# Order of the sample-row q and k projections in the second prompt block, and an earlier start for the cached-key dot products

A Trainium2 kernel in Tile, reviewed for correctness before it was run.

## The reference

~~~python
import math, functools
import jax, jax.numpy as jnp
from jax import lax
import numpy as np
D_MODEL = 1024
BATCH = 1
SEQ = 2048
DEPTH = 1
DEC_BATCH = 8
DEC_SEQ = 8
PAST_LEN = 4096
PAGE_SIZE = 128
D_MIX = D_MODEL
HD_A = 64
H_A = (D_MIX // 2) // HD_A
D_A = H_A * HD_A
H_B = 4
DV_B = (D_MIX - D_A) // H_B
DK_B = DV_B // 2
D_B = H_B * DV_B
GATE_RANK = 16
GATE_TAU = 16.0
GLA_CHUNK = 64
DILATED = ((128, 1), (512, 4), (2048, 16))
MAX_WINDOW = 2048
BAND_BLOCK = 128
ROPE_THETA = 10000.0
EPS = 1e-6
SPLIT_SIZES = (D_A, D_A, D_A, H_B * DK_B, H_B * DK_B, D_B, GATE_RANK, D_A, D_B)
D_IN = sum(SPLIT_SIZES)
kernel_name = 'hymba_dilated_swa_gla_step'
def split_points():
    return [int(i) for i in np.cumsum(SPLIT_SIZES)[:-1]]
def rmsnorm(x, g):
    xf = x.astype(jnp.float32)
    y = xf * lax.rsqrt(jnp.mean(xf * xf, axis=-1, keepdims=True) + EPS)
    return (y * g.astype(jnp.float32)).astype(x.dtype)
def rope(x, pos):
    half = x.shape[-1] // 2
    inv_freq = ROPE_THETA ** (-jnp.arange(half, dtype=jnp.float32) / half)
    ang = pos.astype(jnp.float32)[:, None] * inv_freq[None, :]
    cos = jnp.cos(ang)[None, :, None, :]
    sin = jnp.sin(ang)[None, :, None, :]
    xf = x.astype(jnp.float32)
    x1, x2 = xf[..., :half], xf[..., half:]
    return jnp.concatenate([x1 * cos - x2 * sin, x2 * cos + x1 * sin], axis=-1).astype(x.dtype)
def softmax_attend(s, v, out_spec):
    m = jnp.max(s, axis=-1, keepdims=True)
    p = jnp.exp(s - m)
    den = jnp.sum(p, axis=-1)
    o = jnp.einsum(out_spec, p, v) / den[..., None]
    return o, m[..., 0] + jnp.log(den)
def dilated_branch_prompt(q, k, v, window, dil):
    B, S, H, hd = q.shape
    n_keys = window // dil + 1
    lm = S // dil
    nb = -(-lm // BAND_BLOCK)
    lp = nb * BAND_BLOCK
    def by_residue(a):
        a = a.reshape(B, lm, dil, H, hd).transpose(0, 2, 1, 3, 4)
        a = jnp.pad(a, ((0, 0), (0, 0), (0, lp - lm), (0, 0), (0, 0)))
        return a.reshape(B, dil, nb, BAND_BLOCK, H, hd)
    def with_prev(a):
        prev = jnp.concatenate([jnp.zeros_like(a[:, :, :1]), a[:, :, :-1]], axis=2)
        return jnp.concatenate([prev, a], axis=3)
    qr = by_residue(q)
    kk = with_prev(by_residue(k))
    vv = with_prev(by_residue(v))
    qi = jnp.arange(BAND_BLOCK)[:, None] + BAND_BLOCK
    ki = jnp.arange(2 * BAND_BLOCK)[None, :]
    dist = qi - ki
    key_m = (jnp.arange(nb)[:, None, None] - 1) * BAND_BLOCK + ki[None]
    valid = (dist >= 0) & (dist < n_keys) & (key_m >= 0)
    s = jnp.einsum('brnqhd,brnkhd->brnqhk', qr, kk) * (hd ** -0.5)
    s = jnp.where(valid[None, None, :, :, None, :], s, -jnp.inf)
    o, lse = softmax_attend(s, vv, 'brnqhk,brnkhd->brnqhd')
    o = o.reshape(B, dil, lp, H, hd)[:, :, :lm].transpose(0, 2, 1, 3, 4).reshape(B, S, H, hd)
    lse = lse.reshape(B, dil, lp, H)[:, :, :lm].transpose(0, 2, 1, 3).reshape(B, S, H)
    return o, lse
def dilated_branch_sample(q, k_buf, v_buf, window, dil):
    T = q.shape[1]
    W = k_buf.shape[1] - T
    hd = q.shape[-1]
    n_keys = window // dil + 1
    idx = W + jnp.arange(T)[:, None] - dil * jnp.arange(n_keys)[None, :]
    valid = idx >= 0
    idx = jnp.maximum(idx, 0)
    kg = k_buf[:, idx]
    vg = v_buf[:, idx]
    s = jnp.einsum('bthd,btnhd->bthn', q, kg) * (hd ** -0.5)
    s = jnp.where(valid[None, :, None, :], s, -jnp.inf)
    return softmax_attend(s, vg, 'bthn,btnhd->bthd')
def dilated_mixture(results):
    outs = jnp.stack([r[0] for r in results], axis=0)
    lses = jnp.stack([r[1] for r in results], axis=0)
    alpha = jax.nn.softmax(lses, axis=0)
    return jnp.einsum('gblh,gblhd->blhd', alpha, outs)
def attend_prompt(q, k, v):
    qf, kf, vf = (a.astype(jnp.float32) for a in (q, k, v))
    return dilated_mixture([dilated_branch_prompt(qf, kf, vf, w, d) for w, d in DILATED])
def attend_sample(k_past, v_past, q, k, v):
    qf = q.astype(jnp.float32)
    k_buf = jnp.concatenate([k_past.astype(jnp.float32), k.astype(jnp.float32)], axis=1)
    v_buf = jnp.concatenate([v_past.astype(jnp.float32), v.astype(jnp.float32)], axis=1)
    return dilated_mixture([dilated_branch_sample(qf, k_buf, v_buf, w, d) for w, d in DILATED])
def gla_chunked(q, k, v, log_a, s0):
    B, L, H, dk = q.shape
    dv = v.shape[-1]
    c = math.gcd(L, GLA_CHUNK)
    n = L // c
    def to_chunks(a):
        return a.astype(jnp.float32).reshape(B, n, c, H, a.shape[-1]).transpose(1, 0, 3, 2, 4)
    causal = jnp.tril(jnp.ones((c, c), dtype=bool))
    def step(state, xs):
        qc, kc, vc, gc = xs
        b = jnp.cumsum(gc, axis=2)
        diff = b[:, :, :, None, :] - b[:, :, None, :, :]
        decay = jnp.exp(jnp.where(causal[:, :, None], diff, -jnp.inf))
        scores = jnp.einsum('bhtk,bhsk,bhtsk->bhts', qc, kc, decay)
        o = (jnp.einsum('bhts,bhsv->bhtv', scores, vc)
             + jnp.einsum('bhtk,bhkv->bhtv', qc * jnp.exp(b), state))
        b_last = b[:, :, -1]
        state = (jnp.exp(b_last)[..., None] * state
                 + jnp.einsum('bhsk,bhsv->bhkv', kc * jnp.exp(b_last[:, :, None] - b), vc))
        return state, o
    s_fin, o = lax.scan(step, s0.astype(jnp.float32),
                        (to_chunks(q), to_chunks(k), to_chunks(v), to_chunks(log_a)))
    return o.transpose(1, 0, 3, 2, 4).reshape(B, L, H, dv), s_fin
def mixer_layer(x, pos, attend, s0, norm_w, w_in, w_gate_up, b_gate, q_norm_w, k_norm_w,
                gla_norm_w, w_out):
    B, L, _ = x.shape
    h = rmsnorm(x, norm_w)
    z = h @ w_in
    q, k, v, qb, kb, vb, g_lr, gate_a, gate_b = jnp.split(z, split_points(), axis=-1)
    heads = lambda a, nh: a.reshape(B, L, nh, -1)
    q = rope(rmsnorm(heads(q, H_A), q_norm_w), pos)
    k = rope(rmsnorm(heads(k, H_A), k_norm_w), pos)
    v = heads(v, H_A)
    o_a = attend(q, k, v)
    log_a = jax.nn.log_sigmoid((g_lr @ w_gate_up + b_gate).astype(jnp.float32)) / GATE_TAU
    o_b, s_fin = gla_chunked(heads(qb, H_B) * (DK_B ** -0.5), heads(kb, H_B), heads(vb, H_B),
                             heads(log_a, H_B), s0)
    o_b = rmsnorm(o_b, gla_norm_w)
    mixed = jnp.concatenate(
        [o_a.reshape(B, L, D_A) * jax.nn.silu(gate_a.astype(jnp.float32)),
         o_b.reshape(B, L, D_B) * jax.nn.silu(gate_b.astype(jnp.float32))], axis=-1)
    y = x + mixed.astype(x.dtype) @ w_out
    return y, k, v, s_fin
def setup_inputs(seed: int = 0) -> dict:
    key = jax.random.key(seed)
    ks = jax.random.split(key, 13)
    win = min(MAX_WINDOW, PAST_LEN)
    nrm = lambda kk, shape, scale: scale * jax.random.normal(kk, shape, dtype=jnp.float32)
    return {
        'x_prompt': nrm(ks[0], (BATCH, SEQ, D_MODEL), 1.0),
        'x_sample': nrm(ks[1], (DEC_BATCH, DEC_SEQ, D_MODEL), 1.0),
        'cache_k_win': nrm(ks[2], (DEPTH, DEC_BATCH, win, H_A, HD_A), 1.0),
        'cache_v_win': nrm(ks[3], (DEPTH, DEC_BATCH, win, H_A, HD_A), 1.0),
        'state_gla': nrm(ks[4], (DEPTH, DEC_BATCH, H_B, DK_B, DV_B), 1.0),
        'norm_w': 1.0 + nrm(ks[5], (DEPTH, D_MODEL), 0.02),
        'w_in': nrm(ks[6], (DEPTH, D_MODEL, D_IN), D_MODEL ** -0.5),
        'w_gate_up': nrm(ks[7], (DEPTH, GATE_RANK, H_B * DK_B), GATE_RANK ** -0.5),
        'b_gate': nrm(ks[8], (DEPTH, H_B * DK_B), 0.1),
        'q_norm_w': 1.0 + nrm(ks[9], (DEPTH, HD_A), 0.02),
        'k_norm_w': 1.0 + nrm(ks[10], (DEPTH, HD_A), 0.02),
        'gla_norm_w': 1.0 + nrm(ks[11], (DEPTH, DV_B), 0.02),
        'w_out': nrm(ks[12], (DEPTH, D_MIX, D_MODEL), D_MIX ** -0.5),
    }
def reference(x_prompt, x_sample, cache_k_win, cache_v_win, state_gla, norm_w, w_in, w_gate_up,
              b_gate, q_norm_w, k_norm_w, gla_norm_w, w_out):
    bp, sp, _ = x_prompt.shape
    bs, ts, _ = x_sample.shape
    pos_p = jnp.arange(sp)
    pos_s = PAST_LEN + jnp.arange(ts)
    keep_p = min(MAX_WINDOW, sp)
    hp, hs = x_prompt, x_sample
    kp_l, vp_l, sp_l, ks_l, vs_l, ss_l = [], [], [], [], [], []
    for layer in range(DEPTH):
        params = (norm_w[layer], w_in[layer], w_gate_up[layer], b_gate[layer], q_norm_w[layer],
                  k_norm_w[layer], gla_norm_w[layer], w_out[layer])
        s0 = jnp.zeros((bp, H_B, DK_B, DV_B), dtype=jnp.float32)
        hp, kp, vp, st_p = mixer_layer(hp, pos_p, attend_prompt, s0, *params)
        att_s = functools.partial(attend_sample, cache_k_win[layer], cache_v_win[layer])
        hs, kn, vn, st_s = mixer_layer(hs, pos_s, att_s, state_gla[layer], *params)
        kp_l.append(kp[:, sp - keep_p:])
        vp_l.append(vp[:, sp - keep_p:])
        sp_l.append(st_p.astype(state_gla.dtype))
        ks_l.append(kn)
        vs_l.append(vn)
        ss_l.append(st_s.astype(state_gla.dtype))
    return (hp, hs, jnp.stack(kp_l), jnp.stack(vp_l), jnp.stack(sp_l),
            jnp.stack(ks_l), jnp.stack(vs_l), jnp.stack(ss_l))
_drawn_inputs = setup_inputs
def setup_inputs(seed=0):
    import zlib
    import numpy as np
    out = dict(_drawn_inputs(seed))
    spreads = {}
    factors = {'q_norm_w': 62.511, 'gla_norm_w': 18.548}
    for name, (base, spread) in spreads.items():
        noise = np.random.default_rng([zlib.crc32(name.encode()), seed]).standard_normal(out[name].shape)
        drawn = base * np.exp(spread * noise) if base else spread * noise
        out[name] = __import__('jax').numpy.asarray(drawn.astype(out[name].dtype))
    for name, factor in factors.items():
        out[name] = (out[name] * factor).astype(out[name].dtype)
    return out
~~~

## The kernel before

This version passed the check below.

Parts that the change does not touch are left out, as marked.

~~~python
from contextlib import ExitStack
import concourse.bass as bass
import concourse.tile as tile
from concourse import mybir
from concourse._compat import with_exitstack
F32 = mybir.dt.float32
F32R = mybir.dt.float32r
F16 = mybir.dt.float16
BF16 = mybir.dt.bfloat16
I32 = mybir.dt.int32
AF = mybir.ActivationFunctionType
ALU = mybir.AluOpType
AX = mybir.AxisListType
PSUM = bass.MemoryType.PSUM
DRAM = bass.MemoryType.DRAM
P = 128
D = 1024
KT = D // P
NH = 8
HD = 64
S = 2048
NT = S // P
NS = 64
EPS = 1e-6
BIG = 3.0e38
LEVELS = [1, 2, 4, 8, 16, 32, 64]
H_SCALE = 2.0**10
W_SCALE = 2.0**14
Q_SCALE = 2.0**14
K_SCALE = 2.0**11
M_SCALE = 2.0**14
P_SCALE = 2.0**10
V_SCALE = 2.0**-20
BLOCKS = {
# ... lines 35 to 43 left out
def tile_hymba(ctx: ExitStack, tc: tile.TileContext, A: dict):
    nc = tc.nc
    PE, ACT, DVE, POOL, SP = nc.tensor, nc.scalar, nc.vector, nc.gpsimd, nc.sync
    ACT.preload_act_table_set("natural_log_exp_and_others")
    dram = ctx.enter_context(tc.tile_pool(name="dram", bufs=1, space=DRAM))
    def scratch(name, rows, cols):
        return dram.tile([rows, cols], F32, name=name)
    RT = S + NS
# ... lines 52 to 65 left out
    h_d = dram.tile([NT * P, 2 * KT * P], F16, name="h_d")
    kp_d = dram.tile([S, 2 * NH * HD], F16, name="kp_d")
    qp_d = dram.tile([S, 2 * NH * HD], F16, name="qp_d")
    vp_d = dram.tile([S, 2 * NH * HD], F16, name="vp_d")
# ... lines 70 to 79 left out
    cp = ctx.enter_context(tc.tile_pool(name="const", bufs=1))
    def const(name, shape, src, dt=F32, eng=None):
        t = cp.tile(shape, dt, name=name)
        (eng or SP).dma_start(t[:], src)
        return t
    ident = const("ident", [P, P], A["c_ident"])
    nw = const("nw", [P, KT], A["norm_w"][0].rearrange("(k p) -> p k", p=P))
    ident64 = cp.tile([P, 64], F32, name="ident64")
# ... lines 88 to 91 left out
    ones = cp.tile([P, 1], F32, name="ones")
    DVE.memset(ones[:], 1.0)
    ln_h = cp.tile([P, 1], F32, name="ln_h")
    DVE.memset(ln_h[:], 10 * 0.6931471805599453)
    def rsqrt(pool, out, ss, scale, n, w, tag, factor=1.0, eng=None):
        v = pool.tile([P, w], F32, name=f"rv_{tag}", tag=f"rv{w}")
        r = pool.tile([P, w], F32, name=f"rr_{tag}", tag=f"rr{w}")
        a = pool.tile([P, w], F32, name=f"ra_{tag}", tag=f"ra{w}")
        (eng or DVE).tensor_scalar(v[:n], ss, scale, EPS, ALU.mult, ALU.add)
        ACT.activation(r[:n], v[:n], AF.Ln)
        bias = {} if factor == 1.0 else {"bias": ln_h[:n]}
# ... lines 103 to 118 left out
    class gla_core:
        def __init__(self, pools, st, row0, n, C, levels, scan_m, mask, tagp, full=None, keep=None):
            self.keep = keep or (pools[1], 2)
            self.pools, self.st, self.row0, self.n, self.C = pools, st, row0, n, C
            self.levels, self.scan_m, self.mask, self.tagp = levels, scan_m, mask, tagp
            self.full, self.nch = full, n // C
        def load(self):
            gl = self.pools[0]
            row0, n, C, nch, tagp = self.row0, self.n, self.C, self.nch, self.tagp
            zqk = self.zqk = gl.tile([P, nch, 512], F32, name=f"zqk_{tagp}", tag="zqk")
            SP.dma_start(zqk[:C], zqk_d[row0 : row0 + n, :].rearrange("(c p) f -> p c f", p=C))
        def load_gates(self):
            gl = self.pools[0]
            row0, n, C, nch, tagp = self.row0, self.n, self.C, self.nch, self.tagp
            zg = self.zg = gl.tile([P, nch, 16], F32, name=f"zg_{tagp}", tag="zg")
            SP.dma_start(zg[:C], zg_d[row0 : row0 + n, :].rearrange("(c p) f -> p c f", p=C))
        def turn(self):
            gl, gt, ps_t, ps_s, ps_p = self.pools
            n, C, nch, tagp, zqk, zg = self.n, self.C, self.nch, self.tagp, self.zqk, self.zg
            prod = gt.tile([P, nch, 256], F32, name=f"prod_{tagp}", tag="gt", bufs=2)
            POOL.tensor_tensor(prod[:C], zqk[:C, :, 0:256], zqk[:C, :, 256:512], ALU.mult)
            dd = gt.tile([P, nch * 4], F32, name=f"dd_{tagp}", tag="dd")
# ... lines 141 to 144 left out
            Ac = self.Ac = keep.tile(
# ... lines 146 to 153 left out
            kq = keep.tile([P, 2, 2, n], F32, name=f"kq_{tagp}", tag="kqg", bufs=two)
            kT, qT = self.kT, self.qT = kq[:, 0], kq[:, 1]
            gT = keep.tile([17, n], F32, name=f"gT_{tagp}", tag="gT", bufs=two)
            POOL.memset(gT[:], 1.0)
            pg = ps_p.tile([P, 512], F32, name=f"pg_{tagp}", tag="PT")
# ... lines 159 to 161 left out
            for c in range(nch):
                pt = ps_p.tile([P, 512], F32, name=f"ptg_{tagp}_{c}", tag="PT")
# ... lines 164 to 173 left out
        def decay(self):
            gl, gt, ps_t, ps_s, ps_p = self.pools
            n, tagp, gT = self.n, self.tagp, self.gT
            u = ps_p.tile([P, 512], F32, name=f"u_{tagp}", tag="PT")
# ... lines 178 to 182 left out
            la = gt.tile([P, 2, n], F32, name=f"la_{tagp}", tag="gt", bufs=2)
# ... lines 184 to 189 left out
            b = self.b = keep.tile([P, 2, n], F32, name=f"b_{tagp}", tag="bg", bufs=two)
# ... lines 191 to 194 left out
            eb = self.eb = keep.tile([P, 2, n], F32, name=f"eb_{tagp}", tag="eb", bufs=two)
            ACT.activation(eb[:], b[:], AF.Exp, scale=1.0 / 16.0)
        def front(self, li):
            gt, st, n, B = self.pools[1], self.st, self.n, self.levels[li]
            halves = lambda f: f.rearrange("p (m two B) -> p m two B", two=2, B=B)
            M = n // B
            bv = halves(self.b[:].rearrange("p a c -> p (a c)"))
            D = gt.tile([P, 2 * n], F32, name=f"D_{self.tagp}_{B}", tag="D", bufs=2)
# ... lines 203 to 206 left out
            E = st["E"][li % 2]
# ... lines 208 to 224 left out
        def back(self, li):
# ... lines 226 to 228 left out
            sc = ps_s.tile([P, 512], F32, name=f"sc_{self.tagp}_{B}", tag="S")
# ... lines 230 to 258 left out
        def queries(self):
            qe = self.qe = self.keep[0].tile(
# ... lines 261 to 268 left out
        def decayed(self, seg):
            gt, n, tagp = self.pools[1], self.n, self.tagp
            m = 2 * n // seg
            kd = self.kd = gt.tile([P, 2, n], F32, name=f"kd_{tagp}", tag="gt", bufs=2)
# ... lines 273 to 279 left out
        def turned(self):
            gt, ps_t, C, nch, kd = self.keep[0], self.pools[2], self.C, self.nch, self.kd
            pt = ps_t.tile([P, 512], F32, name=f"ptk_{self.tagp}", tag="O")
# ... lines 283 to 286 left out
            kdt = self.kdt = gt.tile([P, nch, 256], F32, name=f"kdt_{self.tagp}", tag="kdt", bufs=1)
            DVE.tensor_copy(kdt[:C].rearrange("p c f -> p (c f)"), pt[:C, : nch * 256])
    def gla_out(gt, O, n, row0, tagp, ss):
        ob = gt.tile([P, 512], F32, name=f"ob_{tagp}", tag="ob", bufs=2)
        ACT.activation(ob[:n], O[:n], AF.Copy)
        SP.dma_start(ob_d[row0 : row0 + n, :], ob[:n])
        for h in range(4):
            jk = gt.tile([P, P], BF16, name=f"obq_{tagp}_{h}", tag="obq", bufs=2)
# ... lines 295 to 306 left out
    def chain(*gens):
        for g in gens:
            yield from g
    WAIT = object()
    def weave(*parts, until=()):
        until = list(until or parts)
        parts = list(parts)
        for p in parts:
# ... lines 315 to 325 left out
    W = S
    with ExitStack() as c1:
        ps_Y, ps_S, ps_P, ps_O = (
            c1.enter_context(tc.tile_pool(name=f"ps_{n}", bufs=2, space=PSUM)) for n in "YSPO"
        )
        kp = c1.enter_context(tc.tile_pool(name="p1c", bufs=1))
        sm = c1.enter_context(tc.tile_pool(name="sm", bufs=2))
        wp = c1.enter_context(tc.tile_pool(name="wp", bufs=3))
        c_in, c_dot, c_first, c_att, c_b3 = (ExitStack() for _ in range(5))
        def right(stack, name, bufs):
            return stack.enter_context(
                tc.tile_pool(name=name, bufs=bufs, side="right", reuse_waits="tile")
# ... lines 338 to 344 left out
        at1 = c_att.enter_context(tc.tile_pool(name="at1", bufs=1))
        sp = c_att.enter_context(tc.tile_pool(name="sp", bufs=3))
        ptp = c_att.enter_context(tc.tile_pool(name="ptp", bufs=3))
        op = c_att.enter_context(tc.tile_pool(name="op", bufs=7))
        ap_ = c_att.enter_context(tc.tile_pool(name="ap", bufs=2))
        vp = c_att.enter_context(tc.tile_pool(name="vp", bufs=11))
        def const1(name, shape, src, dt=F32):
            t = kp.tile(shape, dt, name=name)
# ... lines 353 to 367 left out
        def attend(tag, nh, nb, scores, mask, vf, nmf, denf, OT, pre=None, post=None, neg=-1.0):
            w = nb * P
            t = {}
            def qk():
                s_ps = ps_S.tile([P, 512], F32, name=f"s_{tag}", tag="S")
                s = t["s"] = sp.tile([P, 512], F32, name=f"p_{tag}", tag="s")
                for i in range(nh):
                    prods = scores(i)
                    for n, (q, k) in enumerate(prods):
# ... lines 377 to 379 left out
                        )
                    if nh == 2 or i % 2:
                        yield
                for i in range(nh):
# ... lines 384 to 390 left out
            def tr():
                p_ps = ps_P.tile([P, 512], F32, name=f"t_{tag}", tag="PT")
# ... lines 393 to 398 left out
                pt = t["pt"] = ptp.tile([P, 2, 512], F16, name=f"pt_{tag}", tag="pt")
# ... lines 400 to 402 left out
            def pv():
                for i in range(nh):
                    o_ = OT(i)
                    for n in range(2 * nb):
# ... lines 407 to 410 left out
                        )
                    if nh == 2 or i % 2:
                        yield
                if post:
                    post()
            return [pre, qk, tr, pv]
        def added(out, O):
            o4 = O.rearrange("p (h c d) -> p h c d", c=2, d=HD)
            split_[0] += 2
            l = ptp.tile([P, 4, HD], F32, name=f"ol_{split_[0]}", tag="ol", bufs=1)
# ... lines 421 to 423 left out
        early_ht = ap_.tile([P, 4, 2, D], F16, name="early_ht", tag="kk", bufs=1)
        def fetch(t):
            n = NS if t == "s" else P
            if t in (0, 1, 2, 3):
                if t % 2 == 0:
                    early.append(ap_.tile([P, 2, D], F32, name=f"x_{t}", tag="qq"))
                x = xs[t] = early[-1][:, t % 2]
            elif t == "s":
                x = xs[t] = xp.tile([P, D], F32, name=f"x_{t}", tag="ht", bufs=1)
            else:
                x = wr.tile([P, 2, 528], F32, name=f"x_{t}", tag="wr")[:, :, :512]
# ... lines 435 to 438 left out
        def prep(t):
# ... lines 440 to 445 left out
            if t == "s":
                hs = hps.tile([P, KT, 2 * NS], F16, name="hs")
                hi, lo = hs[:, :, 0:NS], hs[:, :, NS:]
            else:
                hl = hp.tile([P, 2, KT, n], F16, name=f"hl_{u}", tag="hl")
                hi, lo = hl[:, 0], hl[:, 1]
            ss = sm.tile([P, 1], F32, name=f"ss_{u}", tag="ss")
            jk = zp.tile([P, D], BF16, name=f"jk_{u}", tag="z1")
            ACT.activation(as_x(jk[:n]), x[:n], AF.Square, accum_out=ss[:n])
            rs = sm.tile([P, 1], F32, name=f"rs_{u}", tag="rs")
            rsqrt(sm, rs[:n], ss[:n], 1.0 / D, n, 1, f"x{u}", H_SCALE)
            if t != "s":
                if t < 4:
                    ht = early_ht[:, t]
                else:
                    ht = xp.tile([P, 2, D], F16, name=f"ht_{u}", tag="ht", bufs=1)[:]
# ... lines 462 to 472 left out
            for half in range(2):
                pt = ps_P.tile([P, 512], F32, name=f"ptx_{u}_{half}", tag="PT")
# ... lines 475 to 486 left out
        def reload(t):
            hl = hp.tile([P, 2, KT, P], F16, name=f"hr_{t}", tag="hl")
# ... lines 489 to 494 left out
        def spread_max(v, tag):
            pt = ps_P.tile([P, 512], F32, name=f"mx_{tag}", tag="PT")
            PE.transpose(pt[:1, 0:P], v, ident[:])
            m = sm.tile([1, 1], F32, name=f"mm_{tag}", tag="mm")
# ... lines 499 to 504 left out
        def load_w(name, between=(), behind=()):
# ... lines 506 to 510 left out
            mx = sm.tile([P, KT], F32, name=f"wm_{name}", tag="wm")
            for k in range(KT):
                if k % 2 == 0:
                    pair = wr.tile([P, 2, 528], F32, name=f"wr_{name}_{k}", tag="wr")
# ... lines 515 to 523 left out
            for k in range(KT):
# ... lines 525 to 528 left out
                else:
                    tag = {} if name in ("q", "k", "qkb") else {"bufs": 1}
                    jk = zp.tile(
# ... lines 532 to 541 left out
            m1 = sm.tile([P, 1], F32, name=f"w1_{name}", tag="w1")
            DVE.tensor_reduce(m1[:], mx[:], AX.X, ALU.max)
            pw = kp.tile([P, 1], F32, name=f"pw_{name}")
# ... lines 545 to 551 left out
            inv = kp.tile([P, 1], F32, name=f"wi_{name}")
            DVE.tensor_scalar(inv[:], pw[:], 1.0 / (W_SCALE * sh), None, ALU.mult)
            nws = sm.tile([P, KT], F32, name=f"ns_{name}", tag="ns")
            r = sm.tile([P, 1], F32, name=f"pr_{name}", tag="pr")
# ... lines 556 to 558 left out
            w = wp.tile([P, 2, KT, 528], F16, name=f"w_{name}", tag="w")
# ... lines 560 to 571 left out
        gmax = {n_: kp.tile([P, NT + 1], F32, name=f"gmax_{n_}") for n_ in "ab"}
        heads = {}
        def qk_take(nm_, i, g, z, inv, n, t, row0):
            if i == 0:
                zs = xp.tile([P, 2, 512], F32, name=f"zs_{nm_}_{t}", tag="zs", bufs=1)
                ss = sm.tile([P, 2 * NH], F32, name=f"qs_{nm_}_{t}", tag="qs")
                cs = sm.tile([P, 2, 64], F32, name=f"cs_{nm_}_{t}", tag="cs")
# ... lines 579 to 581 left out
            sq = zp.tile([P, 512], F32, name=f"sq_{nm_}_{t}", tag="z1")
# ... lines 583 to 589 left out
        def qk_post(names, n, t):
# ... lines 591 to 593 left out
            rs = sm.tile([P, 2 * NH], F32, name=f"qr_{tag}", tag="qr")
            rsqrt(sm, rs[:n, : g * NH], ss[:n, : g * NH], 1.0 / HD, n, g * NH, tag, eng=POOL)
            i0 = "qk".index(names[0])
            ct = sm.tile([P, 2, 2, 64], F32, name=f"ct_{tag}", tag="ct", bufs=1)
            POOL.tensor_tensor(
# ... lines 599 to 601 left out
            t1 = zp.tile([P, 2, 512], F32, name=f"t1_{tag}", tag="z3", bufs=1)
            t2 = zp.tile([P, 2, 512], F32, name=f"t2_{tag}", tag="z4", bufs=1)
# ... lines 604 to 624 left out
        def post(name, z, inv, n, t):
# ... lines 626 to 628 left out
            if name == "qkb":
                o = zp.tile([P, 512], F32, name=f"zq_{t}", tag="z1")
                ACT.activation(o[:n], z, AF.Copy, scale=inv[:n])
                SP.dma_start(zqk_d[rows, :], o[:n])
            elif name == "g0":
                o = zp.tile([P, 512], F32, name=f"zg0_{t}", tag="z1")
                ACT.activation(o[:n, :272], z, AF.Copy, scale=inv[:n])
                SP.dma_start(zg_d[rows, :], o[:n, 0:16])
                SP.dma_start(ga_d[rows, 0:256], o[:n, 16:272])
            elif name == "g1":
                o = zp.tile([P, 512], F32, name=f"zg1_{t}", tag="z1")
                ACT.activation(o[:n, :256], z, AF.Copy, scale=inv[:n])
                SP.dma_start(ga_d[rows, 256:512], o[:n, :256])
            elif name == "gb":
                o = zp.tile([P, 512], F32, name=f"zgb_{t}", tag="z2")
                ACT.activation(o[:n], z, AF.Copy, scale=inv[:n])
                SP.dma_start(gb_d[rows, :], o[:n])
            elif name == "vb":
                o = zp.tile([P, 512], F32, name=f"vbs_{t}", tag="z2")
                ACT.activation(o[:n], z, AF.Copy, scale=inv[:n])
                SP.dma_start(vb_d[rows, :], o[:n])
            elif name == "v":
                o = zp.tile([P, 512], F32, name=f"vs_{t}", tag="z2")
                ACT.activation(o[:n], z, AF.Copy, scale=inv[:n])
                SP.dma_start(vn_s if t == "s" else vw_p[rows, :], o[:n])
                if t == "s":
                    SP.dma_start(v_d[rows, :], o[:n])
                    return
                p_ = xp.tile([P, NH, 2, HD], F16, name=f"vp_{t}", tag="vp", bufs=1)
                h, l = p_[:, :, 0], p_[:, :, 1]
                src = z.rearrange("p (h d) -> p h d", h=NH)
                ACT.activation(h, src, AF.Copy, scale=V_SCALE)
                DVE.scalar_tensor_tensor(l, src, V_SCALE, h, ALU.mult, ALU.subtract)
                SP.dma_start(vp_d[rows, :], p_[:].rearrange("p h a d -> p (h a d)"))
            elif name in ("q", "k"):
                names = name if t in (0, 1, 2, 3) else "qk"
                if qk_take(name, names.index(name), len(names), z, inv, n, t, row0):
                    for nm_, o in qk_post(names, n, t).items():
                        qk_store(nm_, o, n, t, rows)
        def qk_store(nm_, o, n, t, rows):
            if nm_ == "k":
                SP.dma_start(kn_s if t == "s" else kw_p[rows, :], o[:n])
            if t == "s":
                if nm_ == "q":
                    ACT.activation(o[:n], o[:n], AF.Copy, scale=unq[:n])
                SP.dma_start((q_d if nm_ == "q" else k_d)[rows, :], o[:n])
                return
            p_ = xp.tile([P, NH, 2, HD], F16, name=f"{nm_}p_{t}", tag=f"{nm_}p", bufs=1)
            src = o.rearrange("p (h d) -> p h d", h=NH)
            h, l = p_[:, :, 0], p_[:, :, 1]
            if nm_ == "k":
                ACT.activation(h, src, AF.Copy, scale=scl["k"][:])
                DVE.scalar_tensor_tensor(l, src, scl["k"][:], h, ALU.mult, ALU.subtract)
            else:
                ACT.activation(h, src, AF.Copy)
                DVE.tensor_tensor(l, src, h, ALU.subtract)
            SP.dma_start(
                (qp_d if nm_ == "q" else kp_d)[rows, :], p_[:].rearrange("p h a d -> p (h a d)")
            )
        def sample_sum(acc, w, hs, c0, ncol):
            prods = [(part, k) for k in range(KT) for part in range(2)]
            for i, (part, k) in enumerate(prods):
                PE.matmul(
                    acc[:, :ncol], hs[:, k, :], w[:, part, k, c0 : c0 + ncol],
                    start=(i == 0), stop=(i == len(prods) - 1),
                )
            a = zp.tile([P, 2, 512], F32, name=f"za_{cnt[0]}", tag="z4", bufs=1)[:NS, 0]
# ... lines 696 to 707 left out
        def queries(m, pp):
            q = qs_[m, pp] = ap_.tile([P, 2, 4, 512], F16, name=f"qq_{m}_{pp}", tag="qq")
# ... lines 710 to 714 left out
        def unit(m, pp, br, x):
# ... lines 716 to 721 left out
            else:
                key, prev, dct, nb = (x, m), (x, m - 1), v2, (2 if m else 1)
                sel = sel_k = lambda ap: by4(ap, 512 * m, x)
            swap = nb == 2 and m % 2 == 0 and (br == 2 or x == 0)
            T = {}
            def pre():
# ... lines 728 to 738 left out
                vt = vp.tile(
# ... lines 740 to 747 left out
                T["o"] = op.tile([P, 4, 66], F32, name=f"o_{br}_{m}_{pp}_{x}", tag="o")
            def OT(i):
                if "O" not in T:
                    T["O"] = ps_O.tile([P, 512], F32, name=f"O_{br}_{m}_{pp}_{x}", tag="O")
# ... lines 752 to 781 left out
        def turned3(r):
            for nm_, src, nb in (("q", qp_d, 16), ("k", kp_d, 8)):
                t = b3.tile([P, nb, P], F16, name=f"T3_{nm_}_{r}", tag=f"T{nm_}")
                SP.dma_start_transpose(t[:, 0:8], by16(src, r))
                T3[r][nm_] = t
        def branch3(r):
            T = T3[r]
            def pre():
# ... lines 790 to 797 left out
                T["v"] = b3.tile([P, 1024], F16, name=f"v3_{r}", tag="v3")
                SP.dma_start(T["v"][:], by16(vp_d[:], r))
                for a in range(2):
                    T["o", a] = op.tile([P, 4, 66], F32, name=f"o3_{r}_{a}", tag="o")
            def OT(a, i):
                if ("O", a) not in T:
                    T["O", a] = ps_O.tile([P, 512], F32, name=f"O3_{r}_{a}", tag="O")
# ... lines 805 to 829 left out
        def dot(out, kt, qt, tag):
            sk = sk_state["pool"]
            pr = sk.tile([P, 512], F32, name=f"pr_{tag}", tag="pr", bufs=1)
# ... lines 833 to 840 left out
        def sample_keys(b, t):
            sk = sk_state["pool"]
            qt = sk_state["q", t] = sk.tile([P, 512], F32, name=f"qb_{b}_{t}", tag="qbc")
            SP.dma_start(qt[:], q_s[8 * b + t : 8 * b + t + 1, :].to_broadcast([P, 512]))
            k3 = sk_state["k3", t] = sk.tile([P, 512], F32, name=f"k3_{b}_{t}", tag="k3")
            SP.dma_start(k3[:], ck[b].rearrange("(m r) c -> r m c", r=16)[t])
            if t < 4:
                k2 = sk_state["k2", t] = sk.tile([P, 512], F32, name=f"k2_{b}_{t}", tag="k2")
                SP.dma_start(k2[:], ck[b, W - 512 : W, :].rearrange("(j r) c -> r j c", r=4)[t])
        def sample_scores(b, t):
            if t == 0:
                sk_state["sc"] = sk_state["pool"].tile(
# ... lines 853 to 859 left out
            if t == 7:
                keep_scores(b, sc)
        def scores_of(batches):
            todo = [(b, t) for b in batches for t in (0, 4, 1, 5, 2, 6, 3, 7)]
            def step(i):
# ... lines 865 to 869 left out
        nwa = kp.tile([P, KT], F32, name="nwa")
# ... lines 871 to 878 left out
        nwo = kp.tile([P, KT], F32, name="nwo")
# ... lines 880 to 882 left out
        m3w = at1.tile([P, 384], F32, name="m3w")
        SP.dma_start(m3w[:], A["c_m3"])
        m3c = at1.tile([P, 384], F32, name="m3c")
# ... lines 886 to 892 left out
        tabs = kp.tile([P, 2, 2, 64], F32, name="tabs")
        scl = {n_: kp.tile([P, 1], F32, name=f"scl_{n_}") for n_ in "qks"}
        for nm_, src in (("q", A["q_norm_w"]), ("k", A["k_norm_w"])):
            i = "qk".index(nm_)
            w = tabs[:, 0, i]
            SP.dma_start(w, src.to_broadcast([P, 64]))
# ... lines 899 to 916 left out
        unq = kp.tile([P, 1], F32, name="unq")
        DVE.reciprocal(unq[:], scl["q"][:])
        kk = ap_.tile([P, NH, 4, 2, P], F16, name="kk", tag="kk", bufs=1)
        from collections import deque
        work, side = deque(), deque()
        def pipeline():
            stage = [None] * 3
            def before(item):
                if item[0]:
                    f, item[0] = item[0], None
                    yield from f()
            while True:
                item = work.popleft() if work else None
# ... lines 930 to 932 left out
                if item:
                    yield from before(item)
                    yield from item[1]()
                if work:
                    yield from before(work[0])
                if stage[2]:
                    yield from stage[2][3]()
                if stage[0]:
                    yield from stage[0][2]()
                stage = [item] + stage[:2]
        pipe = pipeline()
# ... lines 944 to 946 left out
        def project(name, tiles):
# ... lines 948 to 950 left out
            for t in tiles:
# ... lines 952 to 954 left out
                for part, o0, nc_ in halves:
                    acc = ps_Y.tile([P, 512], F32, name=f"acc_{part}_{t}", tag="Y")
# ... lines 957 to 964 left out
                            for i, (a_, p_) in enumerate(((hi, 0), (hi, 1), (lo, 0))):
                                PE.matmul(
                                    z, a_[:, k, :], w[:, p_, k, cols],
                                    start=(k == 0 and i == 0), stop=(k == KT - 1 and i == 2),
                                )
                            if k < KT - 1:
                                yield
                    post(part, z, inv, n, t)
                    yield
        def steps(name):
            return (2 if name == "g" else 1) * (NT * KT + 2)
        credit = rate = 0.0
        def dot_next():
            if side:
                side.popleft()()
        def first(m):
            tiles = list(range(4 * m, 4 * m + 4))
            if m == 0:
                for name in "vqk":
                    for t in (["s"] if name == "v" else []) + tiles:
                        yield from project(name, [t])
                        if name == "v":
                            if t == 0:
                                at_once(load_w("q"))
                            elif t == 3:
                                at_once(load_w("k", (), [4, 5, 6]))
                        elif name == "k":
                            fetch(t + 7)
                            prep(t + 4)
                return
            for t in tiles:
                for name in "vqk":
                    if (name, t) == ("q", 15):
                        at_once(load_w("qkb"))
                    yield from project(name, [t])
                    dot_next()
                if t < 9:
                    fetch(t + 7)
                if t < 12:
                    prep(t + 4)
            if m == 1:
                for name in "qk":
                    yield from project(name, ["s"])
        for m in range(4):
            for _ in first(m):
                credit += 3 * rate
                while credit >= 1:
                    credit -= 1
                    pump()
            queries(m, 0)
            for pp in range(2):
                for br in (1, 2):
                    for x in range(4):
                        work.extend(unit(m, pp, br, x))
            rate = 0.62
            if m == 1:
                side.extend(scores_of(range(6)))
        c_first.close()
        order = {"qkb": [12, 13, 14, 15, *range(12)]}
        order.update((n_, list(range(NT))) for n_ in ("g", "gb"))
        uses = [(n_, t) for n_ in order for t in order[n_]]
        ahead.update((u, uses[i + 3][1]) for i, u in enumerate(uses[:-3]) if i)
        b3 = right(c_b3, "b3", 2)
        for r in range(16):
            work.extend(branch3(r))
        def attention():
            while pump():
                yield
        def rest(*names):
            for t in ["s"] + order[names[0]]:
                for name in names:
                    yield from project(name, [t])
        def dots():
            while side:
                side.popleft()()
                yield
        att = [attention(), 5.2 * len(work)]
        host = [rest("qkb"), steps("qkb")]
        weave(host, att, [chain(load_w("g"), load_w("vb")), 4 * KT], [dots(), len(side) + 3])
        c_b3.close()
        c_dot.close()
        c_att.close()
        c_gla = ExitStack()
        gst, gl, gt, gc = (
            c_gla.enter_context(tc.tile_pool(name=n_, bufs=b_, reuse_waits="tile"))
            for n_, b_ in (("gst", 1), ("gl", 2), ("gt", 1), ("gc", 1))
        )
        gpools = (gl, gt, ps_O, ps_S, ps_P)
        masks = gc.tile([P, len(LEVELS), 32], F32, name="gmask")
        scan_m = gc.tile([P, 256], F32, name="scan_m")
        wgu = gc.tile([17, 256], F32, name="wgu")
# ... lines 1056 to 1068 left out
        ):
            for i in range(m):
                t = gst.tile(shape, F32, name=f"{nm_}{i}")
                eng.memset(t[:], 0.0)
                lst.append(t)
        full = gst.tile([P, 8, P], F32, name="full")
        POOL.memset(full[:], 0.0)
        mixed = set()
        ob_ss = kp.tile([P, 4 * (NT + 1)], F32, name="ob_ss")
# ... lines 1078 to 1081 left out
        def chunk(core, gc):
# ... lines 1083 to 1086 left out
            U = ps_O.tile([P, 512], F32, name=f"U_{gc}", tag="O")
# ... lines 1088 to 1094 left out
            O = ps_O.tile([P, 512], F32, name=f"O_{gc}", tag="O")
            for p in range(2):
# ... lines 1097 to 1101 left out
                for j in range(2):
                    h = 2 * p + j
                    PE.matmul(
                        O[:, h * P : (h + 1) * P], full[:, c * 4 + h, :],
                        vb[:, h * P : (h + 1) * P], start=(gc == 0), stop=(gc == 0 or j == 1),
                    )
            for p in range(2):
# ... lines 1109 to 1118 left out
        def fetch_vb(gc):
            vb = vbs[gc] = gl.tile([P, 512], F32, name=f"vb_{gc}", tag="vb")
# ... lines 1121 to 1124 left out
        def gla_prompt():
            NE, NL = S // 256, len(LEVELS)
# ... lines 1127 to 1130 left out
            cores[0].load()
            yield from upto("g0", 1)
            cores[0].load_gates()
            gla_tables()
# ... lines 1135 to 1139 left out
            for e in range(NE + 1):
# ... lines 1141 to 1143 left out
                for s in range(NL + 2):
                    if core and s < NL:
                        core.front(s)
                    if last and s == 0:
                        last.turned()
                        for c in range(2):
                            yield from upto("vb", 2 * e - 2 + c)
                            fetch_vb(2 * e - 2 + c)
                    if core and s >= 2:
# ... lines 1153 to 1160 left out
                    if s == 3 and nxt:
                        yield from upto("g0", 2 * e + 3)
                        nxt.load()
                        nxt.load_gates()
# ... lines 1165 to 1174 left out
        def sample_gla():
# ... lines 1176 to 1178 left out
            g1 = c_sg.enter_context(tc.tile_pool(name="sg1", bufs=1, reuse_waits="tile"))
            scn = g1.tile([P, NS], F32, name="scan_s")
            SP.dma_start(scn[:], A["c_scan_s"])
            bm = g1.tile([NS, 8], F32, name="bm")
            SP.dma_start(bm[:], A["c_bm"])
            yield from upto("g0", "s")
            yield from upto("vb", "s")
            vb = g1.tile([NS, 512], F32, name="vb_s")
            SP.dma_start(vb[:], vb_d[S : S + NS, :])
            own = g1.tile([P, 512], F32, name="own", tag="vx")
# ... lines 1189 to 1215 left out
            for p in range(2):
                qxs = g1.tile([P, 8, 72], F32, name=f"qxs_{p}", tag="qxs")
# ... lines 1218 to 1221 left out
                S0 = g1.tile([P, 8, 256], F32, name=f"S0_{p}", tag="S0")
# ... lines 1223 to 1230 left out
                O = ps_O.tile([P, 512], F32, name=f"O_s{p}", tag="O")
# ... lines 1232 to 1242 left out
                ob = g1.tile([NS, 256], F32, name=f"ob_s{p}", tag="ob")
                ACT.activation(ob[:], O[:NS, 0:256], AF.Copy)
                SP.dma_start(ob_d[S : S + NS, p * 256 : (p + 1) * 256], ob[:])
                for j in range(2):
                    h = 2 * p + j
                    jk = gt.tile([P, P], BF16, name=f"obq_s{h}", tag="obq", bufs=2)
# ... lines 1249 to 1253 left out
                for j in range(2):
# ... lines 1255 to 1257 left out
                    for q in range(2):
                        sq = sd[:, 4 * q : 4 * q + 4, :]
                        vx = g1.tile([NS, 4, P], F32, name=f"vx_{h}_{q}", tag="vx")
# ... lines 1261 to 1270 left out
                        U = ps_O.tile([P, 512], F32, name=f"U_s{h}{q}", tag="O")
# ... lines 1272 to 1282 left out
        def late_dots():
# ... lines 1284 to 1286 left out
            sk_state["pool"] = c_sk.enter_context(
                tc.tile_pool(name="sk3", bufs=2, reuse_waits="tile")
# ... lines 1289 to 1291 left out
            for i in range(len(todo) + 2):
                while "pins" not in st:
                    yield WAIT
                with ExitStack() as order:
# ... lines 1296 to 1304 left out
                    if 0 < i <= len(todo):
                        b, t = todo[i - 1]
                        if t == 0:
                            scs.append(sk_state["pool"].tile(
# ... lines 1309 to 1311 left out
                        for g, k_ in ((1, sk_state["k3", t]), (0, sk_state["k2", t % 4])):
                            pr = sk_state["pool"].tile(
# ... lines 1314 to 1343 left out
        cb = c1.enter_context(tc.tile_pool(name="cb", bufs=2, reuse_waits="tile"))
        cb1 = c1.enter_context(tc.tile_pool(name="cb1", bufs=1, reuse_waits="tile"))
        place = lambda t: slice(0, 1) if t == "s" else slice(t + 1, t + 2)
        p2, smx, smxa = (cb1.tile([P, NT + 1], F32, name=n_) for n_ in ("p2", "smx", "smxa"))
        va = cb1.tile([P, 2], F32, name="va")
        for i, c_ in enumerate((2048.0 / M_SCALE, 1.0 / (P_SCALE * W_SCALE * H_SCALE * V_SCALE))):
            DVE.tensor_scalar(va[:, i : i + 1], powers["v"][:], c_, None, ALU.mult)
        ob_rs = cb1.tile([P, 4 * (NT + 1)], F32, name="ob_rs")
# ... lines 1352 to 1360 left out
        def gates(t, n, rows):
            pool, tag = (cb1, "zs") if t == "s" else (cb, "z")
            z = pool.tile([P, 2, 512], F32, name=f"zl_{t}", tag=tag)
# ... lines 1364 to 1366 left out
            a = cb1.tile([P, 2, 512], F32, name=f"sa_{t}", tag="sa")
# ... lines 1368 to 1377 left out
        def normed(t, n, rows):
            pool, tag = (cb1, "obs") if t == "s" else (cb, "ob")
            ob = pool.tile([P, 512], F32, name=f"obl_{t}", tag=tag)
# ... lines 1381 to 1386 left out
        ident16 = cb1.tile([P, P], F16, name="ident16")
        DVE.tensor_copy(ident16[:], ident[:])
        def parts_of(tag, mix):
            mt = cb.tile([P, 2, D], F16, name=f"mt_{tag}", tag="mt")
# ... lines 1391 to 1393 left out
        def turned(tag, mt):
            mhl = cb.tile([P, 2, KT, P], F16, name=f"mh_{tag}", tag="mh")
            for a in range(2):
                pt = ps_S.tile([P, KT, P], F16, name=f"tm_{tag}_{a}", tag="S")
# ... lines 1398 to 1401 left out
        def sample_parts(mix):
            n = NS
            mh = cb.tile([P, KT, P], F16, name="mh_s", tag="mh")
            for half in (1, 0):
                pt = ps_P.tile([P, 512], F32, name=f"mt_s_{half}", tag="PT")
# ... lines 1407 to 1416 left out
        def finish(tag, n, mixed_parts, xsrc, ydst):
            mh, ml = mixed_parts
            x = cb.tile([P, D], F32, name=f"xr_{tag}", tag="xr")
# ... lines 1420 to 1425 left out
            for nh in range(2):
# ... lines 1427 to 1435 left out
                Y = ps_Y.tile([P, 512], F32, name=f"Y_{tag}_{nh}", tag="Y")
# ... lines 1437 to 1449 left out
        def combine(t):
            rows = slice(t * P, (t + 1) * P)
            oc = cb.tile([P, 3, NH, 66], F32, name=f"oc_{t}", tag="oc")
            for g, src in enumerate((o1_d, o2_d, o3_d)):
                SP.dma_start(oc[:, g].rearrange("p h d -> p (h d)"), src[rows, :])
            mix = cb.tile([P, D], F32, name=f"mix_{t}", tag="mix")
# ... lines 1456 to 1459 left out
            mn = cb.tile([P, NH], F32, name=f"mn_{t}", tag="mn")
            w = cb.tile([P, 3, NH], F32, name=f"w_{t}", tag="w")
            dw = cb.tile([P, 3, NH], F32, name=f"dw_{t}", tag="dw")
# ... lines 1463 to 1476 left out
            for g, eng in ((0, DVE), (1, POOL), (2, POOL)):
                t_ = cb1.tile([P, NH, HD], F32, name=f"tc_{t}_{g}", tag=f"t{g}")
# ... lines 1479 to 1489 left out
        def sample_out():
            mix = cb.tile([P, D], F32, name="mix_s", tag="mix")
            (ga, gw), ob = mixes.pop("s")
            oa = cb1.tile([P, 512], F32, name="oa_s", tag="t1")
            for u in range(2):
                SP.dma_start(oa[:NS, 256 * u : 256 * u + 256], oa_d[NS * u : NS * u + NS, :])
            for i, (a_, b_) in enumerate(((oa, ga), (ob, gw))):
# ... lines 1497 to 1499 left out
                )
            yield from finish("s", NS, sample_parts(mix), x_s, y_s)
        mixes = {}
        def first_mixes():
# ... lines 1504 to 1511 left out
        def prompt_out():
            for t in range(NT):
# ... lines 1514 to 1517 left out
                if t == NT - 1:
                    while "attended" not in mixed:
                        yield WAIT
                    yield from sample_out()
                for i, _ in enumerate(finish(f"{t}", P, mixes.pop(t), x_p[rows, :], y_p[rows, :])):
                    if i == 1 and t + 2 < NT:
# ... lines 1524 to 1529 left out
        inv_o = cb1.tile([P, 2], F32, name="inv_o")
        for nh in range(2):
            DVE.tensor_copy(inv_o[:, nh : nh + 1], loaded[f"o{nh}"][1][:])
        inv_y = cb1.tile([P, NT + 1, 2], F32, name="inv_y")
# ... lines 1534 to 1536 left out
        hm = ss1.tile([P, 4], F32, name="hm")
        SP.dma_start(hm[:], A["c_hm"])
        P3x = ss1.tile([P, 4, 8, 36], F32, name="P3x")
        POOL.memset(P3x[:], 0.0)
        P2x = ss1.tile([P, 4, 4, 36], F32, name="P2x")
        POOL.memset(P2x[:], 0.0)
        qx = ss1.tile([P, 4, 8, 32], F32, name="qx")
        POOL.memset(qx[:], 0.0)
        vs_t = ss1.tile([NS, 512], F32, name="vs_t")
        SP.dma_start(vs_t[:], v_d[S : S + NS, :])
        ksT = ss1.tile([P, 4, NS], F32, name="ksT")
        QUADS = [(u, bb) for u in range(2) for bb in range(2)]
        def sample_new():
            for nm_, src in (("q", q_d), ("k", k_d)):
                x = ssk.tile([NS, 512], F32, name=f"ls_{nm_}", tag="k1")
                SP.dma_start(x[:], src[S : S + NS, :])
                pt = ps_P.tile([P, 512], F32, name=f"ts_{nm_}", tag="PT")
# ... lines 1554 to 1567 left out
        def sample_pair(bp):
            Sc = ss1.tile([P, 2, 128], F32, name=f"Sc_{bp}", tag="Sc")
# ... lines 1570 to 1572 left out
            R = ps_O.tile([P, 512], F32, name=f"R_{bp}", tag="O")
            Scg = ss1.tile([P, 4, 2, 32], F32, name=f"Scg_{bp}", tag="Scg")
# ... lines 1575 to 1594 left out
            for bb in range(2):
                b = 2 * bp + bb
                k1 = ssk.tile([P, 512], F32, name=f"k1_{b}", tag="k1")
                SP.dma_start(k1[:], ck[b, W - 128 : W, :])
                pt = ps_P.tile([P, 512], F32, name=f"tk1_{b}", tag="PT")
# ... lines 1600 to 1603 left out
                k1T = ssk.tile([P, 512], F32, name=f"k1T_{b}", tag="k1T")
# ... lines 1605 to 1608 left out
            sm_ = ss1.tile([P, 448], F32, name=f"sm_{bp}", tag="smask")
            SP.dma_start(sm_[:], A["c_smask"][bp])
            mc = ss1.tile([P, 64], F32, name=f"mc_{bp}", tag="smc")
            SP.dma_start(mc[:], A["c_smult"][bp])
            pr = ss1.tile([P, 448], F32, name=f"spr_{bp}", tag="spr")
            sml = ss1.tile([P, 4], F32, name=f"sml_{bp}", tag="sml")
# ... lines 1615 to 1628 left out
            T = ps_P.tile([P, 512], F32, name=f"T_{bp}", tag="PT")
# ... lines 1630 to 1632 left out
            P1 = ss1.tile([P, P], F32, name=f"P1_{bp}", tag="P1")
            ACT.activation(P1[:], T[:, 0:P], AF.Copy)
            Pn = ss1.tile([NS, P], F32, name=f"Pn_{bp}", tag="Pn")
# ... lines 1636 to 1647 left out
            OS = ps_O.tile([P, 512], F32, name=f"OS_{bp}", tag="O")
# ... lines 1649 to 1673 left out
            for ps, of in src:
                v = ssk.tile([P, 2, 2, 512], F32, name=f"sv_{bp}_{i}", tag="sv", bufs=3)
# ... lines 1676 to 1680 left out
            t_ = ssk.tile([P, 256], F32, name=f"so_{bp}", tag="k1T")
# ... lines 1682 to 1686 left out
            oo = ss1.tile([P, HD], F32, name=f"soo_{bp}", tag="soo")
# ... lines 1688 to 1695 left out
        def sample_attention():
            sample_new()
            for bp in range(4):
                yield from sample_pair(bp)
            mixed.add("attended")
        weave(out, [sample_attention(), 4 * 16])
_INS = [
# ... lines 1703 to 1705 left out
_OUTS = [
# ... lines 1707 to 1712 left out
def _constants():
# ... lines 1714 to 1716 left out
    pos = np.concatenate([np.arange(2048), np.tile(4096 + np.arange(8), 8)]).astype(np.float32)
# ... lines 1718 to 1760 left out
def kernel(**inputs):
    import numpy as _np
    import concourse.bacc as _bacc
    import concourse.tile as _tile
    from concourse import mybir as _mybir
    from concourse.bass_utils import run_bass_kernel_spmd as _run
    nc = _bacc.Bacc("TRN2", target_bir_lowering=False, num_devices=1)
    arrays, aps = {}, {}
    given = {n: _np.ascontiguousarray(inputs[n]) for n in _INS}
    given.update(_constants())
    for name, a in given.items():
        arrays[f"in_{name}"] = a
        aps[name] = nc.dram_tensor(
            f"in_{name}", a.shape, _mybir.dt.from_np(a.dtype), kind="ExternalInput"
        ).ap()
    for name, shape in _OUTS:
        aps[name] = nc.dram_tensor(
# ... lines 1778 to 1784 left out
~~~

## The change

The sample rows' q projection moves to the front of the second block of prompt tiles, so that the dot products against the cached keys can be queued there rather than after the block. To allow this, q and k of the sample rows go through norm and rope one at a time, as tiles 0 to 3 already do; the k half stays at the block's end. Dot steps now ride along with tiles 5, 6 and 7 of that block, which leaves fewer of them for the later attention weave.

~~~diff
--- before.py
+++ after.py
@@ -660,9 +660,9 @@
                 ACT.activation(h, src, AF.Copy, scale=V_SCALE)
                 DVE.scalar_tensor_tensor(l, src, V_SCALE, h, ALU.mult, ALU.subtract)
                 SP.dma_start(vp_d[rows, :], p_[:].rearrange("p h a d -> p (h a d)"))
             elif name in ("q", "k"):
-                names = name if t in (0, 1, 2, 3) else "qk"
+                names = name if t in (0, 1, 2, 3, "s") else "qk"
                 if qk_take(name, names.index(name), len(names), z, inv, n, t, row0):
                     for nm_, o in qk_post(names, n, t).items():
                         qk_store(nm_, o, n, t, rows)
         def qk_store(nm_, o, n, t, rows):
@@ -991,21 +991,24 @@
                         elif name == "k":
                             fetch(t + 7)
                             prep(t + 4)
                 return
+            if m == 1:
+                yield from project("q", ["s"])
+                side.extend(scores_of(range(6)))
             for t in tiles:
                 for name in "vqk":
                     if (name, t) == ("q", 15):
                         at_once(load_w("qkb"))
                     yield from project(name, [t])
-                    dot_next()
+                    if m > 1 or t > 4:
+                        dot_next()
                 if t < 9:
                     fetch(t + 7)
                 if t < 12:
                     prep(t + 4)
             if m == 1:
-                for name in "qk":
-                    yield from project(name, ["s"])
+                yield from project("k", ["s"])
         for m in range(4):
             for _ in first(m):
                 credit += 3 * rate
                 while credit >= 1:
@@ -1016,10 +1019,8 @@
                 for br in (1, 2):
                     for x in range(4):
                         work.extend(unit(m, pp, br, x))
             rate = 0.62
-            if m == 1:
-                side.extend(scores_of(range(6)))
         c_first.close()
         order = {"qkb": [12, 13, 14, 15, *range(12)]}
         order.update((n_, list(range(NT))) for n_ in ("g", "gb"))
         uses = [(n_, t) for n_ in order for t in order[n_]]
~~~

## The check

The check is the build for the chip, then a run in the instruction-level simulator with its race detector on. The run must end, and the outputs must be finite and agree with the reference within bounds. The ways it can end:

A. it passes
B. a data race: two accesses to the same memory (SBUF, PSUM or DRAM) that nothing orders, a PSUM bank conflict among them
C. a semaphore race: a wait that different increments can meet, or an increment or clear that is not ordered with a wait and can change what the wait sees
D. deadlock or hang: instructions wait on each other for ever, whether the build finds the cycle, the simulator stops, or the run times out
E. NaN or inf turns up in an output or on the way
F. wrong values: finite, but they differ from the reference by more than the check allows
G. a read of memory that was never written or still holds another tile's data, or an access out of bounds
H. the build refuses the kernel: no space, an operand or instruction that the hardware rules do not allow, or a check of the builder such as low-precision accumulation
I. the chip stops the program with an error

## The review, before the run

The riskiest point is the new producer-consumer distance for `q_s`. Each dot step reads it through `SP.dma_start(qt[:], q_s[8 * b + t : 8 * b + t + 1, :].to_broadcast([P, 512]))`. Its writer is `SP.dma_start((q_d if nm_ == "q" else k_d)[rows, :], o[:n])` in `qk_store`.

`yield from project("q", ["s"])` runs to its end, including `post(part, z, inv, n, t)`, before `side.extend(scores_of(range(6)))`. The write therefore precedes every read in program order. `q_d` looks like a DRAM pool tile, so the read waits for the write's completion. Two DMAs on the SP queue would not be ordered by the queue alone, as the Trainium skill's "DMA: Bandwidth & Descriptors" says; the tracked dependency supplies the order. The first dot comes after `v` of tile 5, a whole tile later.

The dot steps read q, the input `ck` and their own tiles. The sample k, still projected at the end of the block, is read from `k_d` only by `sample_new`, much later.

Single-name mode for `"s"`:
- `names.index(name)` is 0 and `len(names)` is 1 for both q and k, so each allocates its own `zs`, `ss` and `cs` and finishes in the same call. Nothing is held in `heads` from the q call to the k call, which matters because tiles 4 to 7 pass through the `zs` slot (`bufs=1`) in between.
- `ss` has 16 columns and only 8 are written. The visible read is `ss[:n, : g * NH]`, with g = 1, so no unwritten column is read there.
- `i0 = "qk".index(names[0])` picks the k tables in the second call. Tiles 0 to 3 exercise g = 1 with n = 128. The old sample path exercised n = 64 with g = 2. Only their combination is new.
- `qk_post` does not take `z`, so it cannot read the sample sum late. The sum sits in `z4` (`bufs=1`), and `t2` wants the same slot. The sum's last reader is in `qk_take`, before `t2` is written. The old k half had the same sequence, so there is no slot cycle.
- `rv8`/`rv16` and the other tags already exist with these shapes, so no pool grows.

Inputs at the new position: the q weights were loaded in block 0 by `at_once(load_w("q"))`. `hs` was needed there for `v` of `"s"`. `unq`, `scl` and `tabs` are set before `first` is called. Weight slots: `wp` has three, holding v, q and k. `qkb` takes one at `("q", 15)`, long after the sample k projection.

Dot count: six batches of eight give 48 pairs plus pipeline drain. Block 1 now issues 3 × 3 = 9, and blocks 2 and 3 issue 24, so 33 are gone and roughly 16 remain. `[dots(), len(side) + 3]` takes its weight from what is left, and `dots` drains it before `c_dot.close()`. `dot_next` is safe on an empty deque. Removing the old `side.extend` avoids queueing the steps twice.

The sk pool belongs to `c_dot`, which outlives `c_first`. It must already exist during `first`, because the old code used it in blocks 2 and 3. Its two-slot tags rotate in the same `todo` order as before.

PSUM: the sample accumulator still takes a `ps_Y` slot, with `start=(i == 0)` on its own bank. `first_mm` clears bits only in its own bank, per the skill's "PSUM — Partial Sum Buffer". The order of accumulator tiles changes, but no group overlaps another in a tile.

Attention pumping: the sample q yield merely moves to the front. `work` already holds the block 0 units and their q, k and v rows are written, so early pumping reads nothing unwritten.

Numerics: the same operations run on the same rows, so values should not move.

The place deserving least trust is the hidden middle of `qk_post` at n = 64 and g = 1, where an index could mix the two. Next is slot allocation under the new order. Neither shows a concrete failure.

A 91%, B 1%, C 1%, D 3%, E 0.5%, F 1%, G 1%, H 1%, I 0.5%.
Forecast: A.

## The result

The version passed the check. It also gave the right result on a Trainium2 chip.

## An earlier try

An earlier version of this change deadlocked:

~~~text
DeadlockException: Deadlock detected!
Tile k3_1_5_3129 (needed by I-3130, InstDMACopy from kernel.py::846) is waiting for a slot of tag 'k3' of pool 'sk' (bufs=2); all of that tag's slots are held by k3_1_1_2984, k3_1_4_2871.
Tile k2_1_2_3272 (needed by I-3273, InstDMACopy from kernel.py::849) is waiting for a slot of tag 'k2' of pool 'sk' (bufs=2); all of that tag's slots are held by k2_1_0_2681, k2_1_1_2986.
Tile zs_q_4_1418 (needed by I-1424, InstActivation from kernel.py::584) is waiting for a slot of tag 'zs' of pool 'xp' (bufs=1); all of that tag's slots are held by zs_q_s_1215.
Tile cs_q_6_2135 (needed by I-2136, InstDMACopy from kernel.py::579) is waiting for a slot of tag 'cs' of pool 'sm' (bufs=2); all of that tag's slots are held by cs_q_5_1785, cs_q_s_1217.
Tile ct_qk_5_1898 (needed by I-1899, InstTensorTensor from kernel.py::598) is waiting for a slot of tag 'ct' of pool 'sm' (bufs=1); all of that tag's slots are held by ct_qk_4_1541.
Tile acc_v_5_1593 (needed by I-1594, InstMatmult from kernel.py::966) is waiting for a slot of tag 'Y' of pool 'ps_Y' (bufs=2); all of that tag's slots are held by acc_k_4_1436, acc_q_4_1332.
[cut]
~~~

From that version to this one:

~~~diff
--- before.py
+++ after.py
@@ -655,19 +655,19 @@
                     SP.dma_start(v_d[rows, :], o[:n])
                     return
                 p_ = xp.tile([P, NH, 2, HD], F16, name=f"vp_{t}", tag="vp", bufs=1)
                 h, l = p_[:, :, 0], p_[:, :, 1]
                 src = z.rearrange("p (h d) -> p h d", h=NH)
                 ACT.activation(h, src, AF.Copy, scale=V_SCALE)
                 DVE.scalar_tensor_tensor(l, src, V_SCALE, h, ALU.mult, ALU.subtract)
                 SP.dma_start(vp_d[rows, :], p_[:].rearrange("p h a d -> p (h a d)"))
             elif name in ("q", "k"):
-                names = name if t in (0, 1, 2, 3) else "qk"
+                names = name if t in (0, 1, 2, 3, "s") else "qk"
                 if qk_take(name, names.index(name), len(names), z, inv, n, t, row0):
                     for nm_, o in qk_post(names, n, t).items():
                         qk_store(nm_, o, n, t, rows)
         def qk_store(nm_, o, n, t, rows):
             if nm_ == "k":
                 SP.dma_start(kn_s if t == "s" else kw_p[rows, :], o[:n])
             if t == "s":
                 if nm_ == "q":
                     ACT.activation(o[:n], o[:n], AF.Copy, scale=unq[:n])
~~~

## Which parts matter

Each of these was run through the same check:

- the change without its part at lines 664 to 664 (from `names = name if t in (0, 1, 2, 3) else "qk"`) of the kernel before: deadlocked ("DeadlockException: Deadlock detected! / Tile k3_1_5_3129 (needed by I-3130, InstDMACopy from kernel.py::846) is waiting for a slot of tag 'k3' of pool 'sk' (bufs=2); all of that tag's slots are held by k3_1_1_2984, k3_1_4_2871. / Tile k2_1_2_3272 (needed by I-3273, InstDMACopy from kernel.py::849) is waiting for a slot of tag 'k2' of pool 'sk' (bufs=2); all of that tag's slots are held by k2_1_0_2681, k2_1_1_2986.")
- the change without its part at lines 995 to 995 (from `for t in tiles:`) of the kernel before: produced NaN or inf ("NonfiniteError: q_d_58 has 65536 nan elements, 100%")
- the change without its part at lines 1000 to 1000 (from `dot_next()`) of the kernel before: passed the check

## Why

The change rests on one line: `names = name if t in (0, 1, 2, 3, "s") else "qk"`. The earlier try differs from the passing version only there, and so does the run with that part left out. Both deadlocked with the same lines as far as shown.

**The `zs` slot.** `qk_take` makes `zs` with `bufs=1`. In "qk" mode, q and k of a row block share one `zs`, which stays open until the k half has gone through `qk_post`. Before the change, sample q and sample k were adjacent at the block's end, so no other tile's `zs` came between them. Now sample q stands before tiles 4 to 7 and sample k after them.

In the earlier try the code order is `zs_q_s`, then `zs_q_4`, then `acc_k_4`, then `acc_v_5`, and only after tile 7 the sample k. The build names `zs_q_4_1418` as waiting for `zs_q_s_1215`. `acc_v_5_1593` waits for a `Y` slot; both are held by `acc_k_4_1436` and `acc_q_4_1332`, which stay held while tile 4's q and k cannot be taken into `zs_q_4`.

Sample k needs an accumulator of the same tag `Y`. Tiles of one tag are first written in code order, so it cannot pass `acc_v_5`. `zs_q_s` is freed only after sample k, and that closes the cycle. With "s" in the tuple, q finishes inside its own call and the release of `zs_q_s` no longer waits for sample k. Block 0 uses the same mode for the same reason: its loop is name-major, so q and k of a tile lie far apart there.

**The write of `q_s` before the dots.** In single mode `qk_store` issues the write of `q_d` inside `project("q", ["s"])`, before `side.extend(scores_of(range(6)))`. The reads through `q_s` come later in code, so the tracked dependency makes them wait.

In "qk" mode that write would move to the block's end, behind the nine dot steps of tiles 5, 6 and 7. The dump agrees with this count. If each step loads one entry of `todo`, those nine cover batch 0 and `(1, 0)`. The next two are `(1, 4)` and `(1, 1)`, and their `k3` tiles hold the two slots while `k3_1_5` waits.

So in the earlier try the first nine steps stood ahead of the write, with nothing to wait for. They would have read unwritten bytes had the deadlock not come first. That is an inference, since the body of `step` is left out.

**Sample q must be projected somewhere.** Without the block inserted before `for t in tiles:`, the end of the block projects only k, and no visible line queues the dot steps of batches 0 to 5. Prompt tiles write `qp_d`, and in the visible code only the sample branch writes `q_d`. The run then reported "q_d_58 has 65536 nan elements, 100%". Which read met it is not shown, but 65536 is 128 × 512, the size of the broadcast read of `q_s` in `sample_keys`; the read of `q_d` in `sample_new` is 64 × 512.

**The guard `if m > 1 or t > 4`.** Leaving it out passed. Tile 4 would then issue three more steps, which also follow the sample q in code. The guard is not needed to pass this check.

**Values.** n = 64 with one name per pass is a new combination in `qk_post`. Its middle is left out, but the outputs agreed with the reference.

Not settled: whether the change saves time; keeping the old `side.extend` as well, or keeping the old "qk" loop at the end (both not run).

## On a chip

The version also gave the right result on a Trainium2 chip, so little stays open beyond timings that this run did not meet. The order of the `q_d` write and the `q_s` reads must come from a completion wait, since the Trainium skill's "DMA: Bandwidth & Descriptors" says that sharing a queue does not order two DMAs. That such a wait is there rests on the tracked dependency and the clean race detector, not on the chip run.

## The review in hindsight

The forecast was right. The deciding step was the paragraph on single-name mode: nothing is held in `heads` from the q call to the k call, "which matters because tiles 4 to 7 pass through the `zs` slot (`bufs=1`) in between." That is the cycle on which the earlier try deadlocked. The review also put the write of `q_s` ahead of the dots because the call runs through `post`, and it counted nine dot steps in block 1, a count that fits the dump.

One argument is looser than it looks. "It must already exist during `first`, because the old code used it in blocks 2 and 3" shows that the sk pool was open from block 2 on, but the first use is now in block 1. The place where the pool is opened is left out, so the pass settles this rather than that sentence.

The review could also have said that the write of `q_s` and the free `zs` slot hang on the same one-line change. It listed them as separate checks.

## What to carry to other kernels

When one half of a paired step is moved away from the other, list every tile the pair keeps open between the halves and compare its `bufs` with the tiles of that tag written in between; here the one `zs` slot, held from sample q to sample k, closed the deadlock cycle. Check also that the moved half really ends where the new consumer expects it: a projection that only takes its input and stores later can leave the consumer ahead of the write in program order. A condition added in the same change may not be needed to pass the check, as the run without the guard on `dot_next()` shows.
